# A change to a kernel

A Trainium2 kernel in raw Bass. Each change is traced through the code before it is run; then its result is given, and at the end why.

## The inputs

From the reference program:

~~~python
D_MODEL = 1024
BATCH = 1
SEQ = 512
DEPTH = 2
N_MIXERS = 2
N_LRU = (DEPTH + 1) // 2
N_FOX = DEPTH // 2
D_RNN = D_MODEL
LRU_BLOCKS = 16
LRU_BLOCK_DIM = D_RNN // LRU_BLOCKS
CONV_WIDTH = 4
LRU_C = 8.0
N_HEADS = 16
HEAD_DIM = D_MODEL // N_HEADS
Q_BLOCK = 128
D_FF = 4 * D_MODEL
EPS = 1e-6
NEG_INF = -1e30
N_A = DEPTH // 2
N_B = DEPTH - N_A
HEAD_DIM_2 = 64
N_HEADS_2 = D_MODEL // HEAD_DIM_2
N_META = 16
BLOCK = 128
PAD = BLOCK - N_META
D_DECAY_LORA = max(32, int(round(1.8 * D_MODEL ** 0.5 / 32)) * 32)
D_AAA_LORA = max(32, int(round(1.8 * D_MODEL ** 0.5 / 32)) * 32)
D_MV_LORA = max(32, int(round(1.3 * D_MODEL ** 0.5 / 32)) * 32)
D_GATE_LORA = max(32, int(round(0.6 * D_MODEL ** 0.8 / 32)) * 32)
D_FF_2 = int(math.ceil(8 * D_MODEL / 3 / 256)) * 256
CONV_WIDTH_2 = 3
GN_EPS = 64e-5
RMS_EPS = 1e-6
_drawn_inputs = setup_inputs
def setup_inputs(seed=0):
    out = dict(first_inputs(seed))
    for name, value in second_inputs(seed + 1).items():
        if name != "x":
            out[name + "_2"] = value
    return out
def setup_inputs(seed=0):
    import zlib
    import numpy as np
    out = dict(_drawn_inputs(seed))
    spreads = {}
    factors = {'mix_norm': 3.589,
     'lru_b_r': 4.889,
     'lru_b_i': 3.22,
     'fox_q_gain': 8.0,
     'fox_k_gain': 8.0,
     'norm_mix_g_2': 5.287,
     'norm_ffn_g_2': 5.079,
     'ffn_conv_b_2': 24.083,
     'rw_w1_2': 8.0,
     'rw_w2_2': 8.0,
     'rw_a0_2': 4.724,
     'rw_a1_2': 4.767,
     'rw_a2_2': 4.781,
     'rw_lnx_g_2': 64.0,
     'rw_lnx_b_2': 64.0,
     'kv_norm_g_2': 29.882,
     'final_norm_g_2': 8.089,
     'rw_kk_2': 2.825}
    for name, (base, spread) in spreads.items():
        noise = np.random.default_rng([zlib.crc32(name.encode()), seed]).standard_normal(out[name].shape)
        drawn = base * np.exp(spread * noise) if base else spread * noise
        out[name] = __import__('jax').numpy.asarray(drawn.astype(out[name].dtype))
    for name, factor in factors.items():
        out[name] = (out[name] * factor).astype(out[name].dtype)
    return out
~~~

## The kernel

This version passes the check below. Parts that the changes do not touch are left out, as marked.

~~~python
from contextlib import ExitStack
import concourse.bass as bass
from concourse import mybir
F32 = mybir.dt.float32
ALU = mybir.AluOpType
ACT = mybir.ActivationFunctionType
AX = mybir.AxisListType.X
P = 128
D = 1024
KT = D // P
SEQ = 512
META = 16
TOK = SEQ + META
# ... lines 14 to 24 left out
RING = 4
KC = 11
GW = 256
NB = 4
# ... lines 29 to 33 left out
        self.base = {}
    def add(self, name, readers):
        self.base[name] = len(self.readers)
        self.readers += readers
    def read_out(self, g):
        return sum(r == self.readers[g] for r in self.readers[:g + 1])
class Weights:
    def __init__(self):
        self.units = []
        self.base = {}
    def add(self, name, units):
        self.base[name] = len(self.units)
        self.units += units
    def landed(self, u):
        return 16 * sum(len(self.units[v][0]) for v in range(u % RING, u + 1, RING))
# ... lines 49 to 52 left out
def plan_product(k, name, src, cols, readers, kc=None):
    rows = src.shape[0]
    nk = tiles(rows)
    kc = kc or min(nk, KC)
    groups = []
    for c0, c1 in cols:
        for c in range(c0, c1, GW):
            groups.append((c, min(GW, c1 - c)))
    nt = sum(tiles(w) for _, w in groups)
    if isinstance(readers, str):
        readers = [readers] * nt
    norm, k.norm_due = k.norm_due, None
    head = tiles(groups[0][1]) if norm else nt
    k.psum.add(name, readers[:head])
    if norm:
        k.psum.add(norm, ["act"])
        k.psum.readers += readers[head:]
    k.norm_in[name] = (norm, head)
    units, done = [], k.psum.base[name]
    for n, (c, w) in enumerate(groups):
        if norm and n == 1:
            done += 1
        for k0 in range(0, nk, kc):
            nkk = min(kc, nk - k0)
            copies = []
            full = min(rows - k0 * P, nkk * P) // P
            if full:
                copies.append((0, P, 0, full, w, src[k0 * P:(k0 + full) * P, c:c + w].rearrange("(t p) n -> p t n", p=P)))
            if full < nkk:
                left = rows - (k0 + full) * P
                copies.append((0, left, full, full + 1, w, src[(k0 + full) * P:rows, c:c + w].rearrange("(t p) n -> p t n", t=1)))
            last = k0 + nkk == nk
            if last:
                done += tiles(w)
                free = ("full", done)
            else:
                k.n_used += 1
                free = ("used", k.n_used)
            units.append((copies, free))
    k.weights.add(name, units)
    k.products[name] = (rows, nk, kc, groups)
# ... lines 94 to 96 left out
def product(pe, k, name, rhs, ready, after=None, width=None):
    rows, nk, kc, groups = k.products[name]
    g = k.psum.base[name]
    u = k.weights.base[name]
    first = True
    for c, w in groups:
        nt = tiles(w)
        for k0 in range(0, nk, kc):
            nkk = min(kc, nk - k0)
            pe.wait_ge(k.w_landed[u % RING], k.weights.landed(u))
            slot = k.ring[:, u % RING]
            for j in range(nt):
                m = min(P, w - j * P)
                if k0 == 0:
                    take(pe, k, g + j)
                bank = k.pp[(g + j) % NB]
                for kk in range(nkk):
                    kt = k0 + kk
                    kp = min(P, rows - kt * P)
                    if first and j == 0:
                        ready(kt)
                    for h in range(2):
                        r = rhs(kt, h)
                        mm = pe.matmul(bank[0:m, h, 0:r.shape[1]], slot[0:kp, kk, j * P:j * P + m], r,
                                       start=kt == 0, stop=kt == nk - 1)
                if k0 + nkk == nk:
                    mm.then_inc(k.full, 1)
                elif j == nt - 1:
                    mm.then_inc(k.used, 1)
            u += 1
        g += nt
        if first and k.norm_in[name][0]:
            sum_squares(pe, k, k.norm_in[name][0])
            g += 1
        first = False
        if after:
            after(g)
def take(pe, k, g):
    if g >= NB:
        o = g - NB
        pe.wait_ge(k.read[k.psum.readers[o]], k.psum.read_out(o))
def filled(eng, k, g):
    eng.wait_ge(k.full, g + 1)
# ... lines 140 to 144 left out
def freed(k, g, ins):
    ins.then_inc(k.read[k.psum.readers[g]], 1)
ONE, TWO, SEVEN, SIX, FOUR, FIVE, THREE = range(7)
class Steps:
    def __init__(self, sem, base):
        self.sem, self.base = sem, base
# ... lines 151 to 158 left out
def plan_seven(k, name, src, pairs, row0=0, nk=None, s1_apart=True):
    nk = nk or tiles(src.shape[0])
    norm, k.norm_due = k.norm_due, None
    one = ["act"] + ["dve"] * 6
# ... lines 163 to 170 left out
    for n, (c1, c2) in enumerate(pairs):
# ... lines 172 to 176 left out
        else:
            for c, odd, i in ((c1, 0, SIX if s1_apart else FIVE), (c1, 1, SIX), (c2, 0, SEVEN), (c2, 1, FOUR)):
                half = rows[:, c:c + GW].rearrange("(t q p) n -> q p t n", q=2, p=P)[odd]
# ... lines 180 to 191 left out
def block_landed(eng, k, name, n, block):
    u = k.weights.base[name]
    u += 2 * n + block // 2 if k.sevens[name][2] else 4 * n + block
    eng.wait_ge(k.w_landed[u % RING], k.weights.landed(u))
def product_seven(pe, k, name, X, S, T, hw, ready, summed, turned=False, ahead=None, apart=False):
    pairs, nk, whole, norm = k.sevens[name]
    half = nk // 2
    for n in range(len(pairs)):
        a11, a12, a21, a22 = weight_blocks(k, name, n)
        s1, s2, s4 = S[:3]
        stationary = {ONE: a11, TWO: a12, SEVEN: S[3] if len(S) > 3 else a21, SIX: s2, FOUR: a22, FIVE: a11 if s1 is None else s1, THREE: s4}
        moving = {ONE: X[:, 0:nk:2, 0:hw], TWO: X[:, 1:nk:2, 0:hw], SEVEN: in_place(X, T, 0, half, hw), SIX: T[1], FOUR: T[2],
# ... lines 204 to 219 left out
        if n == 0 and not apart:
# ... lines 221 to 223 left out
            for kk in range(half):
                for i in (ONE, TWO):
# ... lines 226 to 228 left out
                    if kk == half - 1:
                        mm.then_inc(k.full, 1)
            if norm:
                sum_squares(pe, k, norm)
        for i in todo:
# ... lines 234 to 241 left out
            mm.then_inc(k.full, 1)
# ... lines 243 to 247 left out
    if part in (0, "a21"):
# ... lines 249 to 251 left out
    if part in (0, "s2"):
# ... lines 253 to 266 left out
def input_sums(dve, X, T, a, b, hw, parts, done, which=(0, 1, 2, 3)):
# ... lines 268 to 284 left out
def combine(dve, k, name, n, t, u, hw, add, before=None, middle=None, late=None, early=None):
    before = before or (lambda e, q, w: None)
# ... lines 287 to 320 left out
        self.sem, self.each, self.base = sem, each, each * before
# ... lines 322 to 330 left out
class Quarters:
    def __init__(self, k, name, src, columns, X, inputs, sums, temps):
        self.k, self.name, self.X, self.inputs, self.buffers, self.temps = k, name, X, inputs, sums, temps
        self.last = len(k.psum.readers) - 1
        before, k.n_quarters = k.n_quarters, k.n_quarters + len(columns)
        self.products = Count(k.quarter_products, 26, before)
        self.sums = Count(k.quarter_weight_sums, 28, before)
        self.moves = Count(k.quarter_moves, MOVES, before)
        self.copies = Count(k.quarter_copies, COPIES, before)
# ... lines 340 to 344 left out
        for n, c in enumerate(columns):
            for j in ORDER:
                copies = []
# ... lines 348 to 354 left out
    def landed(self, eng, n, j):
        u = self.unit(n, j)
        eng.wait_ge(self.k.w_landed[u % RING], self.k.weights.landed(u))
# ... lines 358 to 712 left out
def halves(ap):
    return ap.rearrange("p (h n) -> p h n", h=2)
def build(nc, A, out):
# ... lines 716 to 719 left out
    k.psum, k.weights, k.products, k.n_used = Psum(), Weights(), {}, 0
    with ExitStack() as ctx:
# ... lines 722 to 726 left out
        k.pp = [ctx.enter_context(nc.psum_tensor(f"pp{i}", [P, 2, 512], F32)) for i in range(NB)]
        k.bank = [k.pp[i // 2][:, i % 2, :] for i in range(8)]
# ... lines 729 to 743 left out
        k.ring = k.arena[:, 0:RING * KC * GW].rearrange("p (s t n) -> p s t n", s=RING, t=KC)
# ... lines 745 to 760 left out
        k.w_landed = [sem(f"w_landed{i}") for i in range(RING)]
        k.used = sem("w_used")
        k.full = sem("psum_full")
# ... lines 764 to 855 left out
    at, k.col, copies = 0, {}, []
    for name, ap, parts in param_rows(k.A):
        n = ap.shape[0] // P
        for i, part in enumerate(parts):
# ... lines 860 to 879 left out
def load_rows(eng, k, copies):
    for c in copies:
        landed = k.rows_landed if c[0] == 0 else k.rest_landed
        if len(c) == 4:
            t, r, m, src = c
            eng.dma_start(k.prow[r:r + m, t, :], src).then_inc(landed, 16)
        else:
            t, r, m, src, h = c
            eng.dma_start(k.prow[r:r + 1, t, h * HD:(h + 1) * HD], src).then_inc(landed, 16)
# ... lines 889 to 902 left out
def load_weights(sp, k, first, last):
    for u in range(first, last):
        copies, _ = k.weights.units[u]
        if u in k.hold:
            sp.wait_ge(k.hold[u][0], k.hold[u][1])
        if u >= RING:
            free = k.weights.units[u - RING][1]
            if isinstance(free[0], str):
                sp.wait_ge(k.full if free[0] == "full" else k.used, free[1])
# ... lines 912 to 914 left out
        for p0, p1, t0, t1, w, src in copies:
            sp.dma_start(k.ring[p0:p1, u % RING, t0:t1, 0:w], src).then_inc(k.w_landed[u % RING], 16)
# ... lines 917 to 957 left out
        def keep(at, op, base, pattern, row, fill=0.0):
# ... lines 959 to 977 left out
def stage_turn_inputs(k):
# ... lines 979 to 982 left out
    def pe(e):
        e.wait_ge(k.made, IDENT_MADE)
        for t in range(4):
# ... lines 986 to 990 left out
            mm.then_inc(k.full, 1)
        take(e, k, gp)
        e.wait_ge(k.rows_landed, 16 * first_rows(k))
        e.transpose(k.pp[gp % NB][:, 0, 0:P], k.prow[:, 0, :], k.ident[:, :]).then_inc(k.full, 1)
# ... lines 995 to 999 left out
        mm.then_inc(k.full, 1)
# ... lines 1001 to 1017 left out
def turn_other_rows(pe, k):
# ... lines 1019 to 1022 left out
        mm = pe.transpose(k.pp[g % NB][:, 0, (t - 1) * P:t * P], k.prow[:, t, :], k.ident[:, :])
    mm.then_inc(k.full, 1)
def sum_squares(pe, k, name):
    n, hw = k.norms[name]
# ... lines 1027 to 1033 left out
        mm = pe.matmul(k.pp[g % NB][:, h, 0:hw], k.ones[:, :], k.sq[:, 1, h * hw:(h + 1) * hw], start=False, stop=True)
    mm.then_inc(k.full, 1)
def turn_roots(pe, k, name, spans, tail=False):
# ... lines 1037 to 1039 left out
        mm = pe.transpose(k.pp[g % NB][0:b - a, t // 4, t % 4 * P:(t % 4 + 1) * P], k.rs[:, a:b], k.ident[:, :])
# ... lines 1041 to 1044 left out
    mm.then_inc(k.full, 1)
def keep_roots(dve, k, name, spans, tail=False):
# ... lines 1047 to 1051 left out
    full = [t for t, (a, b) in enumerate(spans) if b - a == P]
# ... lines 1053 to 1062 left out
    g, hw = k.psum.base[name], k.norms[name][1]
# ... lines 1064 to 1066 left out
def stage_scale(k, gains, t0, outs=None, square=False, late=False, last=False):
# ... lines 1068 to 1072 left out
    hw = W // 2
# ... lines 1074 to 1079 left out
    def scale(e, f):
        was_read(e, k, src[f])
        for gain, o, ready in zip(gains, outs, (k.h_ready, k.kvn_ready)):
            e.tensor_scalar(o[:, f, t0:TOK], k.x[:, f, t0:TOK], pcol(k, gain, f), None, ALU.mult).then_inc(ready, 1)
# ... lines 1084 to 1127 left out
    hw = (TOK - t0) // 2
    return lambda kt, h: src[:, kt, t0 + h * hw:t0 + (h + 1) * hw]
def h_wait(pe, k, base):
    return lambda kt: pe.wait_ge(k.h_ready, base + kt + 1)
def residual(k, name, t0, scaled=False):
    g = k.psum.base[name]
    hw = (TOK - t0) // 2
# ... lines 1135 to 1164 left out
def residual_adds(k, name, n, t0, hw, product=None, last=True):
# ... lines 1166 to 1176 left out
    def add(e, q, w, y, op, g):
        x = quarter(q)
        ins = e.tensor_tensor(x, x, y, op)
        if g is None:
            ins.then_inc(k.x_written, 1)
        else:
            freed(k, g, ins)
        then(e, q)
# ... lines 1185 to 1200 left out
def by_token(k, q, hw, t0=0):
    return k.rs[:, t0 + q[1] * hw:t0 + (q[1] + 1) * hw].rearrange("p (o n) -> p o n", o=1).to_broadcast([P, 2, hw])
def stage_lru(k):
    t0, hw = META, SEQ // 2
# ... lines 1205 to 1218 left out
    xb, xc, r, i, T, gate = k.xb, k.xc, k.lr, k.li, k.lT, k.lgate
# ... lines 1220 to 1226 left out
    def pe(e):
        product(e, k, "lru_x", h_tile(k, t0), h_wait(e, k, hb))
        turn_other_rows(e, k)
        e.wait_ge(k.wri_loaded, 64)
        for f in range(KT):
            e.wait_ge(conv, f + 1)
            for j in range(2):
# ... lines 1234 to 1238 left out
                mm.then_inc(k.full, 1)
# ... lines 1240 to 1246 left out
    def act(e):
# ... lines 1248 to 1273 left out
        for f in range(KT):
            was_read(e, k, gg + f)
            e.activation(gate[:, f, :], gate[:, f, :], ACT.Gelu_apprx_tanh).then_inc(gelu, 1)
# ... lines 1277 to 1279 left out
    def dve(e):
# ... lines 1281 to 1306 left out
        def gated(f):
            e.wait_ge(gelu, f + 1)
            e.tensor_tensor(gate[:, f, :], gate[:, f, :], xc[:, f, :], ALU.mult).then_inc(y_s, 1)
# ... lines 1310 to 1343 left out
def stage_mlp(k, l):
    t0, hw = META, SEQ // 2
# ... lines 1346 to 1352 left out
    at = NF * SEQ
    X = k.h[:, :, 1 + t0:1 + TOK]
    inputs = [k.work(at + i * 2 * hw, 2, hw) for i in range(18)]
    sums = [k.work(at + (18 + i) * 2 * hw, 2, GW) for i in range(6)] + [k.ring[:, i, KT:KT + 2, :] for i in (2, 3)]
# ... lines 1357 to 1364 left out
    t, u, product = (k.ring[:, i, KT:KT + 2, 0:hw] for i in range(3))
# ... lines 1366 to 1374 left out
    def pe(e):
        def ready(i, kk):
            if i in (ONE, TWO):
                e.wait_ge(k.h_ready, hb + 2 * kk + i + 1)
            elif i in NEEDS:
                tu_s.wait(e, 4 * kk + NEEDS[i])
# ... lines 1381 to 1408 left out
        return e.activation(block(n, i, h), tiled(bank), ACT.Relu, scale=sign)
# ... lines 1410 to 1428 left out
    def dve(e):
        def up_add(n):
            def add(e, q, w, y, op, g):
                f = pair_tile(q, n)
                ins = e.tensor_tensor(hid[:, f:f + 2, q[1] * hw:(q[1] + 1) * hw], w, y, op)
                if g is None:
                    ins.then_inc(made, 1)
                else:
                    freed(k, g, ins)
            return add
        combine(e, k, up, 0, t, u, hw, up_add(0), early=lambda e: quarters_inputs(e, q, 0),
                middle=lambda e: weight_sums(e, k, up, 1, Su, up_s, 0))
# ... lines 1441 to 1458 left out
        for name, sums in zip(downs, (down_s, down_sb)):
            for n in range(2):
                before, add = residual_adds(k, name, n, t0, hw, product, last=name == downs[1])
                turn = name == downs[0] and n == 1
# ... lines 1463 to 1486 left out
def product_tokens(pe, k, name, stationary, ready):
    groups, spans, n = k.products[name]
    g, u = k.psum.base[name], k.weights.base[name]
    for c in groups:
        pe.wait_ge(k.w_landed[u % RING], k.weights.landed(u))
        for j, (a, b) in enumerate(spans):
# ... lines 1493 to 1498 left out
            if j % 2 or j == len(spans) - 1:
                mm.then_inc(k.full, 1)
# ... lines 1501 to 1518 left out
def stage_fox(k):
    t0, hw = META, SEQ // 2
# ... lines 1521 to 1539 left out
    at = 0
# ... lines 1541 to 1563 left out
    T = [k.ring[:, 0:KH, KT + i, 0:hw] for i in range(3)]
# ... lines 1565 to 1572 left out
    X = k.h[:, :, 1 + t0:1 + TOK]
# ... lines 1574 to 1588 left out
    def pe(e):
        product(e, k, "fox_f", h_tile(k, t0), h_wait(e, k, hb))
        def sums(n):
            for j in range(4):
# ... lines 1593 to 1598 left out
                mm.then_inc(k.full, 1)
# ... lines 1600 to 1615 left out
        def scores(n):
            for j, (i, bank, b0, c0) in enumerate(blocks):
# ... lines 1618 to 1621 left out
                mm = e.matmul(b, q[:, n // 2, n % 2, i * P:K_], kT[:, n // 2, n % 2, 0:K_], start=b0 == 0, stop=True,
                              skip_group_check=True)
                if j != 1:
                    mm.then_inc(s_full, 1)
        def turn(n):
# ... lines 1627 to 1634 left out
        def values(f):
# ... lines 1636 to 1640 left out
            for kb in range(4):
                for p in range(2):
                    h = 2 * f + p
                    mm = e.matmul(k.bank[6 + f % 2][p * HD:(p + 1) * HD, kb * P:SEQ], v[:, kb, h * HD:(h + 1) * HD],
                                  pT[:, h % 3, put[kb]:put[kb] + SEQ - kb * P], start=kb == 0, stop=kb == 3,
                                  skip_group_check=True)
# ... lines 1647 to 1660 left out
    def act(e):
# ... lines 1662 to 1669 left out
        def roots(n):
            for j in range(4):
# ... lines 1672 to 1675 left out
                freed(k, g, e.activation(halves(rsq[:, t % 2, 0:SEQ]), k.pp[g % NB][:, :, 0:hw], ACT.Ln,
# ... lines 1677 to 1699 left out
        def v_scaled(n):
            for q, i in (((0, 0), TWO), ((1, 0), FOUR), ((1, 1), None), ((0, 1), THREE)):
# ... lines 1702 to 1705 left out
                for t in (2 * q[1], 2 * q[1] + 1):
                    part = v[:, t, v_col(n, q):v_col(n, q) + GW]
                    e.activation(part, part, ACT.Copy, scale=k.small[:, 50 + t:51 + t]).then_inc(v_s, 1)
# ... lines 1709 to 1715 left out
        def exps(n):
            for j, (i, bank, b0, c0) in enumerate(blocks):
# ... lines 1718 to 1723 left out
        def copies(n):
            for j, (bank, pairs, c0, c1) in enumerate(turns):
# ... lines 1726 to 1730 left out
        for n in range(HEADS + 2):
            if n < HEADS:
                exps(n)
            if 0 <= n - 2 < HEADS:
                copies(n - 2)
# ... lines 1736 to 1738 left out
    def dve(e):
        g = k.psum.base["fox_f"]
        filled(e, k, g)
        freed(k, g, e.tensor_tensor(halves(zf[0:HEADS, :]), k.pp[g % NB][0:HEADS, :, 0:hw], halves(k.rs[0:HEADS, 0:SEQ]), ALU.mult))
# ... lines 1743 to 1751 left out
            def add(e, quarter, w, y, op, g):
                f = (4 * n + (0 if quarter[0] else 2)) % 8
                out = raw[:, f:f + 2, quarter[1] * hw:(quarter[1] + 1) * hw]
                ins = e.tensor_tensor(out, w, y, op)
                if g is None:
                    link(e, k, ins)
                else:
                    freed(k, g, ins)
                    was_read(e, k, g)
                ins = e.tensor_tensor(out, out, by_token(k, quarter, hw), ALU.mult)
                if quarter[1]:
                    ins.then_inc(scaled_s, 1)
            return add
        def v_add(n):
            def add(e, quarter, w, y, op, g):
                t, c = 2 * quarter[1], v_col(n, quarter)
                ins = e.tensor_tensor(v[:, t:t + 2, c:c + GW], w, y, op)
                if g is None:
                    ins.then_inc(v_raw, 1)
                else:
                    freed(k, g, ins)
# ... lines 1773 to 1781 left out
        def normed(n):
            for t in range(4 * n, 4 * n + 4):
# ... lines 1784 to 1790 left out
                else:
                    for p in range(2):
                        rows = slice(p * HD, (p + 1) * HD)
# ... lines 1794 to 1817 left out
        def maxima(n):
            for j, (i, bank, b0, c0) in enumerate(blocks):
# ... lines 1820 to 1825 left out
        def scale(n):
            e.wait_ge(e_s, 4 * n + 4)
            link(e, k, e.reciprocal(rt[:, 4 * n:4 * n + 4], tot[:, 4 * n:4 * n + 4]))
            for j, (i, bank, b0, c0) in enumerate(blocks):
# ... lines 1830 to 1864 left out
        qin_s.wait(e, 1)
        e.tensor_copy(in_place(X, T, 0, KH, hw), Tq[3]).then_inc(diff_s, 1)
        e.wait_ge(qk_s, 3 * KT)
        e.memset(causal[:, 0:3 * P], 0.0).then_inc(causal_s, 1)
        e.tensor_copy(causal[:, 3 * P:4 * P], k.mask_le[:, :]).then_inc(causal_s, 1)
        e.wait_ge(t_full, 3 * HEADS)
        e.memset(k.h[:, :, 0:1], 0.0).then_inc(zero, 1)
        e.wait_ge(zero, 5)
    x_before = list(k.x_before)
# ... lines 1874 to 1879 stand in the diff
    NG = D // GW
    n_norm = k.n_norm
    k.n_norm += 1
    norm = f"norm{n_norm}"
    order = k.norm_order[norm] = len(k.norm_order)
    k.norms[norm] = (n_norm, hw)
    src = k.x_before = list(k.x_ready)
    k.psum.add(norm, ["act"])
    plan_product(k, "rw_k0", A["rw_wk_2"][0], [(0, 2 * GW)], "act")
    plan_product(k, "rw_k1", A["rw_wk_2"][0], [(2 * GW, D)], "act")
    VALUES = ("rw_va", "rw_vb")
    for n, name in enumerate(VALUES):
        plan_seven(k, name, A["rw_wv_2"][0], [(2 * n * GW + GW, 2 * n * GW)])
        k.psum.add(f"rw_ksum{n}", ["dve"] * 4)
    plan_product(k, "rw_g1", A["rw_g1_2"][0], [(0, 160)], "act")
    k.psum.add("rw_low", ["act"])
    low_done = k.psum.base["rw_low"] + 1
    k.weights.add("rw_low", [([(0, P, 0, KT, HD, A[f"rw_{n}1_2"][0].rearrange("(t p) n -> p t n", p=P))], ("full", low_done))
                             for n in "wa"])
    k.psum.add("rw_up", ["act"] * (2 * KT))
    k.weights.add("rw_up", [([(i * HD, (i + 1) * HD, 0, 1, GW, A[f"rw_{n}2_2"][0][:, u * GW:(u + 1) * GW].rearrange(
        "(t p) n -> p t n", t=1)) for i, n in enumerate("wa")], ("full", low_done + 4 * (u + 1))) for u in range(NG)])
    BONUS = ((), (0, 1), (2, 3), (4, 5, 6, 7))
    for u in range(NG):
        plan_product(k, f"rw_r{u}", A["rw_wr_2"][0], [(u * GW, (u + 1) * GW)], "act")
        for f in BONUS[u]:
            k.psum.add(f"rw_bonus{f}", ["dve"])
    B = k.psum.base
# ... lines 1908 to 1915 left out
    mg = k.rw_mg = k.work(6 * KT * TOK + 4 * TOK, 2, TOK)
    both = k.sq[:, 0, :]
# ... lines 1918 to 1925 left out
    spare = [k.arena[:, (i * KC + KT) * GW:(i * KC + KT) * GW + TOK] for i in range(RING)]
# ... lines 1927 to 1932 left out
    (rooted, h_s, xx_s, mix_s, kk_s, sqk_s, root_s, kn_s, cum_s, ex_s, m_s, rk_s, fin_s, bb_s, rest_s) = (
# ... lines 1934 to 1938 left out
    k.rw_bonus = [B[f"rw_bonus{f}"] for f in range(KT)]
    k.rw_last_r = B[f"rw_r{NG - 1}"] + 1
# ... lines 1941 to 1943 left out
    def r_tile(f):
        return B[f"rw_r{f // 2}"] + f % 2
    def sum_tile(f):
        return B[f"rw_ksum{f // 4}"] + f % 4
    def k_tile(f):
        return B[f"rw_k{f // 4}"] + f % 4
    def nth(i, f):
        return KT + 2 * f + i - 3 if i in (3, 4) else f
    def mixed(i, f):
        if i == 0:
            return xm[:, f, :]
        if i == 1:
            return xv[:, f, :]
        return xm[:, (nth(i, f) + 8) % 12, :] if i < IN_RING else h[:, f, :]
    def low_weight(u, i, kt):
        return k.ring[:, (u + i) % RING, kt, 0:HD]
    def up_tile(i, f):
        return B["rw_up"] + 2 * f + i
    def moving(i):
        return lambda kt, half: mixed(i, kt)[:, half * hw:(half + 1) * hw]
    def pe(e):
        def ready(i):
            return lambda kt: e.wait_ge(mix_s, KT * i + kt + 1)
        def pair_sum(g, t):
            take(e, k, g)
            for half in range(2):
                mm = e.matmul(k.pp[g % NB][:, half, 0:hw], k.pair[:, :], t[:, half * hw:(half + 1) * hw], start=True, stop=True)
            mm.then_inc(k.full, 1)
        def sum_apart():
            g = B[norm]
            take(e, k, g)
            for j in (2, 0, 1):
# ... lines 1976 to 1979 left out
                for half in range(2):
                    mm = e.matmul(k.pp[g % NB][:, half, 0:hw], k.ones[:, :], k.sq[:, j, half * hw:(half + 1) * hw],
                                  start=j == 2, stop=j == 1)
            mm.then_inc(k.full, 1)
        def first_half():
            u, g = k.weights.base["rw_k0"], B["rw_k0"]
            for i in range(2):
                e.wait_ge(k.w_landed[(u + i) % RING], k.weights.landed(u + i))
            for f in range(4):
                take(e, k, g + f)
            for kt in range(KT):
                e.wait_ge(mix_s, kt + 1)
                for f in range(4):
                    w = k.ring[:, (u + f // 2) % RING, kt, f % 2 * P:(f % 2 + 1) * P]
                    for half in range(2):
# ... lines 1995 to 2000 stand in the diff
        def ready_value(i, kk):
            if i in (ONE, TWO):
                e.wait_ge(mix_s, KT + 2 * kk + i + 1)
            elif i in NEEDS:
                tv_s.wait(e, NEEDS[i])
        for n, summed in enumerate((summed_a, summed_b)):
            product_seven(e, k, VALUES[n], xv, Sv, Tv, hw, ready_value, summed)
# ... lines 2008 to 2014 stand in the diff
        take(e, k, g)
        for kt in range(KT):
            e.wait_ge(mix_s, 3 * KT + 2 * kt + 2)
            for half in range(2):
                for i in range(2):
                    mm = e.matmul(k.pp[g % NB][i * HD:(i + 1) * HD, half, 0:hw], low_weight(u, i, kt), moving(3 + i)(kt, half),
                                  start=kt == 0, stop=kt == KT - 1)
            if kt == 1:
                mm.then_inc(low_s, 1)
        mm.then_inc(k.full, 1)
        was_read(e, k, g)
        for u in range(NG):
            w = k.weights.base["rw_up"] + u
            e.wait_ge(k.w_landed[w % RING], k.weights.landed(w))
            for j in range(2):
                for i in range(2):
                    take(e, k, up_tile(i, 2 * u + j))
                for half in range(2):
                    for i in range(2):
                        r = slice(i * HD, (i + 1) * HD)
                        mm = e.matmul(k.pp[up_tile(i, 2 * u + j) % NB][:, half, 0:hw], k.ring[r, w % RING, 0, j * P:(j + 1) * P],
                                      both[r, half * hw:(half + 1) * hw], start=True, stop=True)
                        if half:
                            mm.then_inc(k.full, 1)
        for u in range(NG):
            product(e, k, f"rw_r{u}", moving(5), ready(5) if u == 0 else lambda kt: None)
            for f in BONUS[u]:
                e.wait_ge(rk_s, f + 1)
                pair_sum(B[f"rw_bonus{f}"], rk[:, f % 4, :])
    def act(e):
# ... lines 2045 to 2050 left out
        g = B[norm]
        filled(e, k, g)
        freed(k, g, e.activation(halves(k.rs[:, :]), k.pp[g % NB][:, :, 0:hw], ACT.Ln, bias=k.small[:, 40:41], scale=1.0 / D))
        was_read(e, k, g)
        e.activation(k.rs[:, :], k.rs[:, :], ACT.Exp, scale=-0.5).then_inc(rooted, 1)
        def read(g, o):
            filled(e, k, g)
            freed(k, g, e.copy(halves(o), k.pp[g % NB][:, :, 0:hw]))
# ... lines 2059 to 2073 left out
            squared(f)
        keep_first(e, k, VALUES[0], 0, t, hw)
        for f in range(4, KT):
            squared(f)
        for f in range(4):
            rooted_sum(f)
        was_read(e, k, seventh(k, VALUES[0], 0, THREE))
        keep_first(e, k, VALUES[1], 0, t, hw)
        for f in range(4, KT):
# ... lines 2083 to 2092 stand in the diff
        freed(k, g, e.copy(halves(both[HD:P, :]), k.pp[g % NB][HD:P, :, 0:hw]))
        for f in range(KT):
            e.wait_ge(mix_s, 5 * KT + f + 1)
            for i, (o, b) in enumerate(((s, "rw_w0"), (a, "rw_a0"))):
                g = up_tile(i, f)
                filled(e, k, g)
                freed(k, g, e.activation(halves(o[:, f, :]), k.pp[g % NB][:, :, 0:hw], ACT.Sigmoid, bias=pcol(k, b, f)))
        e.wait_ge(kn_s, KT)
        e.wait_ge(rest_s, 1)
# ... lines 2102 to 2112 left out
    def dve(e):
# ... lines 2114 to 2119 left out
        def mix(i, f):
# ... lines 2121 to 2123 left out
            if 2 <= i < IN_RING:
# ... lines 2125 to 2127 left out
                elif n < KT + 12:
                    filled(e, k, B["rw_g1"] + 1)
                else:
                    e.wait_ge(low_s, 1)
            e.scalar_tensor_tensor(mixed(i, f), xx[:, f, :], pcol(k, f"rw_mix{PARAM[ORDER[i]]}", f), h[:, f, :],
                                   ALU.mult, ALU.add).then_inc(mix_s, 1)
        def floored(f):
# ... lines 2135 to 2138 left out
            freed(k, g, e.tensor_scalar(halves(spare[f % 4]), k.pp[g % NB][:, :, 0:hw], 1e-24, None, ALU.max))
# ... lines 2140 to 2155 left out
        e.wait_ge(mix_s, 2 * KT)
# ... lines 2157 to 2161 left out
            def add(e, q, w, y, op, g):
                f = pair_tile(q, n)
                ins = e.tensor_tensor(v[:, f:f + 2, q[1] * hw:(q[1] + 1) * hw], w, y, op)
                if g is None:
                    ins.then_inc(v_s, 1)
                else:
                    freed(k, g, ins)
# ... lines 2169 to 2211 left out
        def bonus(f):
            g = B[f"rw_bonus{f}"]
# ... lines 2214 to 2216 left out
            freed(k, g, e.tensor_tensor(halves(kn[:, f, :]), k.pp[g % NB][:, :, 0:hw], halves(v[:, f, :]), ALU.mult))
# ... lines 2218 to 2261 left out
def stage_rwkv_chunks(k):
# ... lines 2263 to 2271 left out
    at = 0
# ... lines 2273 to 2289 left out
    at = k.h0
# ... lines 2291 to 2300 left out
    def cols(i, f, c, before=0, n=CH):
# ... lines 2302 to 2306 left out
    bank = [k.bank[2 * (k.rw_bonus[f] % NB) + i] for f in (6, 7, 5, 4) for i in range(2)]
# ... lines 2308 to 2315 left out
    def narrow(b, at=0):
# ... lines 2317 to 2325 left out
    def pe(e):
# ... lines 2327 to 2341 left out
        def turn(c, g):
# ... lines 2343 to 2546 left out
    def act(e):
# ... lines 2548 to 2583 left out
        def join_first():
            filled(e, k, k.rw_last_r)
            for f0, f1 in ((0, G), (G, KT - 1), (KT - 1, KT)):
                e.wait_ge(k.rw_inputs, f1)
                e.wait_ge(k.rw_b, f1)
                for p in range(2):
                    for i, src in enumerate((K_, B_) if p else (B_, K_)):
                        e.copy(BKs[rows(p), f0:f1, i, :], X5[rows(p), src, f0:f1, 0:CH]).then_inc(bk_s, 1)
        def join(c):
# ... lines 2593 to 2596 left out
            for p in range(2):
                for i, src in enumerate((K_, B_) if p else (B_, K_)):
# ... lines 2599 to 2689 left out
    k.rw_done = (yc_s, 2 * NCH)
    return Stage(pe, act, dve, pool)
def stage_rwkv_out(k):
    hw = TOK // 2
    y, yb, mg = k.rw_s, k.rw_y, k.rw_mg
    NG = D // GW
    w_g2 = k.A["rw_g2_2"][0]
    for f in range(4):
        k.psum.add(f"rw_mean{f}", ["dve"])
# ... lines 2699 to 2705 stand in the diff
            if f < KT:
                k.psum.add(f"rw_mean{f}", ["dve"])
    plan_seven(k, "rw_o", k.A["rw_wo_2"][0], [(2 * n * GW + GW, 2 * n * GW) for n in range(2)])
    B = k.psum.base
    sq_s, root_s, y_s = (k.sem("gn_" + n) for n in ("square", "root", "gated"))
    KH = KT // 2
    o_s, t_s = weight_steps(k, 2), input_steps(k, 4 * KH)
    T = [k.work(i * KH * hw, KH, hw) for i in range(3)]
    t, u_ = (k.work(3 * KH * hw + i * 2 * hw, 2, hw) for i in range(2))
    rs = k.work(KT * TOK, 4, TOK)
    sq = k.work(KT * TOK + 4 * TOK, 4, TOK)
    S = [k.work(2 * KT * TOK + i * KH * GW, KH, GW) for i in range(3)]
    gate = k.rw_a
    def pe(e):
        e.wait_ge(k.rw_done[0], k.rw_done[1])
        def total(g, src):
            take(e, k, g)
# ... lines 2723 to 2735 stand in the diff
        def ready(i, kk):
            if i in (ONE, TWO):
                e.wait_ge(y_s, 2 * kk + i + 1)
            elif i in NEEDS:
                t_s.wait(e, 4 * kk + NEEDS[i])
        product_seven(e, k, "rw_o", y, S, T, hw, ready, o_s)
    def act(e):
        e.preload_act_table_set("natural_log_exp_and_others")
        e.wait_ge(k.rw_done[0], k.rw_done[1])
        def square(f):
            was_read(e, k, B[f"rw_mean{f}"])
            if f >= 4:
                filled(e, k, B[f"rw_var{f - 4}"])
# ... lines 2749 to 2751 left out
        for u in range(NG):
            for f in (2 * u, 2 * u + 1):
                g = B[f"rw_var{f}"]
# ... lines 2755 to 2757 left out
                freed(k, g, e.activation(halves(rs[:, f % 4, :]), k.pp[g % NB][:, :, 0:hw], ACT.Ln, bias=k.small[:, 41:42],
# ... lines 2759 to 2761 left out
            for j in range(2):
                g = B[f"rw_g2{u}"] + j
                filled(e, k, g)
                freed(k, g, e.copy(halves(gate[:, 2 * u + j, :]), k.pp[g % NB][:, :, 0:hw]))
# ... lines 2766 to 2770 left out
    def dve(e):
        def centre(f):
            g = B[f"rw_mean{f}"]
            filled(e, k, g)
            yf = halves(y[:, f, :])
            freed(k, g, e.scalar_tensor_tensor(yf, k.pp[g % NB][:, :, 0:hw], -1.0 / HD, yf, ALU.mult, ALU.add))
        def finish(f):
            yf = y[:, f, :]
            was_read(e, k, B[f"rw_mean{f}"])
# ... lines 2780 to 2782 left out
            was_read(e, k, B[f"rw_g2{f // 2}"] + f % 2)
            e.tensor_tensor(yf, yf, gate[:, f, :], ALU.mult).then_inc(y_s, 1)
# ... lines 2785 to 2794 left out
        for n in range(2):
            for part in range(2):
                if n == 0:
                    weight_sums(e, k, "rw_o", 0, S, o_s, part)
# ... lines 2799 to 2804 left out
def stage_ffn(k, l):
    t0, first_out, lead = (LAST0, META, 0) if l else (0, 0, 2)
    N_IN, N_OUT = TOK - t0, TOK - first_out
    hw, hd = N_IN // 2, N_OUT // 2
# ... lines 2809 to 2816 left out
    at = 0
# ... lines 2818 to 2830 left out
    X = k.h[:, :, 1 + t0:TOK + 1]
# ... lines 2832 to 2838 left out
    def slot(n, gate, j):
        return 4 * (n % 2) + (0 if gate else 2) + j
    def channel(n, gate, j):
        return 2 * n + j + (0 if gate else NF)
    def pe(e):
        def ready(i, kk):
            if i in (ONE, TWO):
                e.wait_ge(k.h_ready, hb + 2 * kk + i + 1)
            elif i in NEEDS:
                tu_s.wait(e, 4 * kk + NEEDS[i])
# ... lines 2849 to 2853 left out
        product_seven(e, k, up, X, Su, Tu, hw, ready, up_s)
        product_seven(e, k, down, hid, Sd, Td, hd, ready_down, down_s)
    def act(e):
        def taps(n, gate):
            e.wait_ge(second if gate else first, n + 1)
            for j in range(2):
                if n >= 2:
                    e.wait_ge(hid_s, 2 * (n - 2) + j + 1)
                i, f = slot(n, gate, j), channel(n, gate, j)
# ... lines 2863 to 2878 left out
    def dve(e):
# ... lines 2880 to 2882 left out
            def add(e, q, w, y, op, g):
                i = slot(n, q[0], 0)
                o = ub[:, i:i + 2, lead + q[1] * hw:lead + (q[1] + 1) * hw]
                ins = e.tensor_tensor(o, w, y, op)
                if g is None:
                    link(e, k, ins)
                else:
                    freed(k, g, ins)
                    was_read(e, k, g)
                ins = e.tensor_tensor(o, o, by_token(k, q, hw), ALU.mult)
                if q[1]:
                    ins.then_inc(second if q[0] else first, 1)
            return add
        def taps(n, gate):
            for j in range(2):
                i, f = slot(n, gate, j), channel(n, gate, j)
                e.wait_ge(tap, 4 * n + (0 if gate else 2) + j + 1)
                e.wait_ge(second if gate else first, n + 1)
# ... lines 2901 to 2916 left out
        for n in range(2):
            before, add = residual_adds(k, down, n, first_out, hd)
            combine(e, k, down, n, td, ud, hd, add, before)
            if n == 0:
                for part in range(2):
                    weight_sums(e, k, down, 1, Sd, down_s, part)
    def pool(e):
        for g in before_stage:
            was_read(e, k, g)
        if lead:
            e.memset(ub[:, :, 0:lead], 0.0).then_inc(pad, 1)
        for n in range(NU):
            for j in range(2):
                e.wait_ge(silu, 2 * n + j + 1)
                e.wait_ge(conv, 4 * n + 2 + j + 1)
                e.tensor_tensor(hid[:, 2 * n + j, :], cv[:, slot(n, True, j), :], cv[:, slot(n, False, j), :],
# ... lines 2933 to 2939 stand in the diff
    pe.wait_ge(k.w_landed[(u + 3) % RING], k.weights.landed(u + 3))
    take(pe, k, g)
    for kt in range(KT):
        for c in range(4):
            mm = pe.matmul(k.pp[g % NB][c * TAIL:(c + 1) * TAIL, 0, 0:GW], stationary(kt, TOK - TAIL, TOK),
                           k.ring[:, (u + (1, 0, 3, 2)[c]) % RING, kt, 0:GW], start=kt == 0, stop=kt == KT - 1, skip_group_check=True)
    mm.then_inc(k.full, 1)
def read_tail(dve, k, name, v, scale):
# ... lines 2948 to 2950 left out
def stage_stick(k):
    hw = TOK // 2
    hb = k.h_base
    A = k.A
# ... lines 2955 to 2961 left out
    for u in range(2):
        unit = k.weights.base["sb_v0"] + u
        k.weights.units[unit] = (k.weights.units[unit][0], ("full", k.psum.base["sb_v_tail"] + 1))
# ... lines 2965 to 2967 left out
    B = k.psum.base
# ... lines 2969 to 2972 left out
    at = KT * TOK
# ... lines 2974 to 2980 left out
    T = [k.work(at - KT * TOK + i * KH * hw, KH, hw) for i in range(4)]
# ... lines 2982 to 3027 left out
    before = list(k.x_before)
# ... lines 3029 to 3037 left out
    def pe(e):
        def ready(base, sem, parts):
            def f(i, kk):
                if i in (ONE, TWO):
                    if sem is not None:
                        e.wait_ge(sem, base + 2 * kk + i + 1)
                else:
                    if i in NEEDS:
                        parts.wait(e, NEEDS[i])
            return f
        product_seven(e, k, "sb_q", X, S, Tq, hq, ready(hb, k.h_ready, q_in), q_sums)
        product_seven(e, k, "sb_k", kvn, S, T, hw, ready(0, k.kvn_ready, k_in), k_sums)
        turn_roots(e, k, "sb_roots", spans[:4], tail=True)
        product_seven(e, k, "sb_v0", Xv, Sv, Tv, 2 * P, ready(0, None, v_in), v_sums[0], turned=True)
        product_tail(e, k, "sb_v_tail", "sb_v0", lambda kt, a, b: kvn[:, kt, a:b])
        LOW = ((0, 0, 16, 272), (256, 1, 128, 272), (400, 2, 256, 272))
        HIGH = ((0, 0, 272, TOK), (256, 1, 272, TOK), (512, 2, 272, TOK), (768, 3, 384, TOK), (912, 4, 512, TOK))
        def score(u, i):
            n, parts = u // 2, HIGH if u % 2 else LOW
            c, b, t0, t1 = parts[i]
            r = slice(n % 2 * HD, (n % 2 + 1) * HD)
            key = b * P if b < 4 else TOK - TAIL - n // 4 * TAIL
            mm = e.matmul(zcols(u)[:, c:c + t1 - t0], kT[r, n // 2, key:key + P], q[r, n // 2, t0:t1],
                          start=c % 512 == 0, stop=False, skip_group_check=True)
# ... lines 3062 to 3077 left out
        def less(z, c, m, t):
            return e.matmul(z[:, c:c + t.shape[1]], m, t, start=False, stop=True, skip_group_check=True)
        def less_twice(z, c, t):
            return e.matmul(z[:, c:c + 288].rearrange("p (a n) -> p a n", a=2)[:, :, 128:144], nones[:, :],
                            t.rearrange("p (a n) -> p a n", a=1).to_broadcast([P, 2, 16]), start=False, stop=True,
                            skip_group_check=True)
# ... lines 3084 to 3098 left out
        def values(f):
# ... lines 3100 to 3102 left out
            for i, (b, c0, c1, o0) in enumerate(((0, 0, 256, 0), (1, 256, 400, 112), (2, 400, 416, 240), (0, 416, 672, 256),
                                                 (1, 672, 928, 256), (2, 928, 1184, 256), (3, 1184, 1328, 368),
                                                 (4, 1328, 1344, 496))):
                for p in range(2):
                    h = 2 * f + p
                    c = (h if b < 4 else h % 4) * HD
                    mm = e.matmul(ob[p * HD:(p + 1) * HD, o0:o0 + c1 - c0], v[:, b, c:c + HD],
                                  w[:, h % 3, c0:c1], start=i == 0, stop=i == 7, skip_group_check=True)
# ... lines 3111 to 3125 left out
        for p in range(2):
            r = slice(p * HD, (p + 1) * HD)
            for h in range(p, HEADS, 2):
                mm = e.matmul(ob[0:META, h * META:(h + 1) * META], kT[r, h // 2, 0:META], q[r, h // 2, 0:META],
                              start=h == 0, stop=False, skip_group_check=True)
            mm.then_inc(rows_s, 1)
            e.wait_ge(rows_s, p + 1)
        e.matmul(ob[0:META, 0:2 * P].rearrange("p (h t) -> p h t", t=META), k.ident[0:META, 0:META],
                 k.mask_lt[0:META, 0:META].rearrange("p (h t) -> p h t", h=1).to_broadcast([META, HEADS, META]),
                 start=False, stop=False, skip_group_check=True).then_inc(zm_s, 1)
        for n in range(HEADS):
# ... lines 3137 to 3150 left out
            if n == 0:
                e.wait_ge(zm_s, 2)
                e.matmul(ob[0:META, 0:2 * P], ntri[0:META, 0:META], sM[0:META, :], start=False, stop=True,
                         skip_group_check=True).then_inc(trim_s, 1)
# ... lines 3155 to 3184 left out
        for part, i in (((0, 0), TWO), ((1, 0), FOUR), ((1, 1), None), ((0, 1), THREE)):
# ... lines 3186 to 3234 left out
            def add(e, quarter, w, y, op, g):
                f, cols = pair_tile(quarter, n), slice(LAST0 + quarter[1] * hq, LAST0 + (quarter[1] + 1) * hq)
                ins = e.tensor_tensor(product_, w, y, op)
                if g is None:
                    link(e, k, ins)
                else:
                    freed(k, g, ins)
                    was_read(e, k, g)
                link(e, k, e.scalar_tensor_tensor(q[:, f:f + 2, cols], product_, HD ** -0.5, by_token(k, quarter, hq, LAST0),
                                                  ALU.mult, ALU.mult))
            return add
        def k_add(n):
            def add(e, quarter, w, y, op, g):
                f = pair_tile(quarter, n)
                out = kT[:, f:f + 2, quarter[1] * hw:(quarter[1] + 1) * hw]
                ins = e.tensor_tensor(out, w, y, op)
                if g is None:
                    link(e, k, ins)
                else:
                    freed(k, g, ins)
                    was_read(e, k, g)
                e.tensor_tensor(out, out, by_token(k, quarter, hw), ALU.mult)
            return add
        def v_add(n):
            def add(e, quarter, w, y, op, g):
                t, c = 2 * quarter[1], v_col(n, quarter)
                ins = e.tensor_tensor(v[:, t:t + 2, c:c + GW], w, y, op)
                if g is None:
                    ins.then_inc(v_added, 1)
                else:
                    freed(k, g, ins)
# ... lines 3266 to 3280 left out
        for part in range(2):
# ... lines 3282 to 3346 left out
    def pool(e):
# ... lines 3348 to 3353 left out
        e.affine_select(out=mask_tail, in_=mask_tail, compare_op=ALU.is_gt, fill=NEG, base=TAIL - META,
                        pattern=[[TAIL, 4], [1, META]], channel_multiplier=-1).then_inc(tail_s, 1)
        e.wait_ge(tail_s, 2)
        e.affine_select(out=mask_tail, in_=mask_tail, compare_op=ALU.is_ge, fill=NEG, base=META - TAIL,
                        pattern=[[-TAIL, 4], [0, META]], channel_multiplier=1).then_inc(tail_s, 2)
# ... lines 3359 to 3375 left out
def stage_store(k):
# ... lines 3377 to 3387 left out
    def pe(e):
        if norm:
# ... lines 3390 to 3400 left out
            mm.then_inc(k.full, 1)
        for t in range(4):
# ... lines 3403 to 3411 left out
            mm.then_inc(k.full, 1)
# ... lines 3413 to 3450 left out
    at = 0
# ... lines 3452 to 3508 left out
~~~

## The check

Each version is built for the chip and then run in the instruction-level simulator with its race detector on. The run must end, and the outputs must be finite and agree with the reference within bounds. A version can fail by a data race, a semaphore race, a deadlock, NaN or inf, wrong values, a read of memory that it has not written, or a refusal by the build. The simulator fills memory that was never written with NaN and refuses most reads of bytes that still belong to an earlier tile.

## Change 1, to the kernel above

~~~diff
--- before.py
+++ after.py
@@ -1874,6 +1874,8 @@
     plan_pairs(k, "fox_out", False)
     return Stage(pe, act, dve, pool)
 DECAY = 0.6065306597126334
+TAIL = 32
+TQ = TOK // 4
 def stage_rwkv_project(k):
     hw = TOK // 2
     A = k.A
@@ -1995,6 +1997,22 @@
                         mm = e.matmul(k.pp[(g + f) % NB][:, half, 0:hw], w, moving(0)(kt, half), start=kt == 0, stop=kt == KT - 1)
                     if kt == KT - 1:
                         mm.then_inc(k.full, 1)
+        def gate_first():
+            u, g = k.weights.base["rw_g1"], B["rw_g1"]
+            e.wait_ge(k.w_landed[u % RING], k.weights.landed(u))
+            take(e, k, g)
+            for kt in range(KT):
+                e.wait_ge(mix_s, 2 * KT + kt + 1)
+                for half in range(2):
+                    mm = e.matmul(k.pp[g % NB][:, half, 0:hw], k.ring[:, u % RING, kt, 0:P], moving(2)(kt, half),
+                                  start=kt == 0, stop=kt == KT - 1)
+            mm.then_inc(k.full, 1)
+            take(e, k, g + 1)
+            for kt in range(KT):
+                for c in range(4):
+                    mm = e.matmul(k.pp[(g + 1) % NB][c * TAIL:(c + 1) * TAIL, 0, 0:TQ], k.ring[:, u % RING, kt, P:P + TAIL],
+                                  mixed(2, kt)[:, c * TQ:(c + 1) * TQ], start=kt == 0, stop=kt == KT - 1, skip_group_check=True)
+            mm.then_inc(k.full, 1)
         sum_apart()
         first_half()
         product(e, k, "rw_k1", moving(0), lambda kt: None)
@@ -2008,7 +2026,7 @@
             for f in range(4 * n, 4 * n + 4):
                 e.wait_ge(sqk_s, f + 1)
                 pair_sum(sum_tile(f), squares[f % 4])
-        product(e, k, "rw_g1", moving(2), ready(2))
+        gate_first()
         u, g = k.weights.base["rw_low"], B["rw_low"]
         for i in range(2):
             e.wait_ge(k.w_landed[(u + i) % RING], k.weights.landed(u + i))
@@ -2083,10 +2101,11 @@
             rooted_sum(f)
         was_read(e, k, seventh(k, VALUES[1], 0, THREE))
         e.wait_ge(v_s, 2)
-        for j, m in enumerate((P, 32)):
-            g = B["rw_g1"] + j
-            filled(e, k, g)
-            freed(k, g, e.activation(halves(mg[0:m, j, :]), k.pp[g % NB][0:m, :, 0:hw], ACT.Sigmoid))
+        g = B["rw_g1"]
+        filled(e, k, g)
+        freed(k, g, e.activation(halves(mg[:, 0, :]), k.pp[g % NB][:, :, 0:hw], ACT.Sigmoid))
+        filled(e, k, g + 1)
+        freed(k, g + 1, e.activation(mg[:, 1, 0:TQ], k.pp[(g + 1) % NB][:, 0, 0:TQ], ACT.Sigmoid))
         g = B["rw_low"]
         filled(e, k, g)
         e.activation(halves(both[0:HD, :]), k.pp[g % NB][0:HD, :, 0:hw], ACT.Tanh)
@@ -2699,7 +2718,12 @@
     for u in range(NG):
         for f in (2 * u, 2 * u + 1):
             k.psum.add(f"rw_var{f}", ["act"])
-        plan_product(k, f"rw_g2{u}", w_g2, [(u * GW, (u + 1) * GW)], "act")
+        k.psum.add(f"rw_g2{u}", ["act"] * 2)
+        part = w_g2[:, u * GW:(u + 1) * GW]
+        copies = [(0, P, 0, 1, GW, part[0:P].rearrange("(t p) n -> p t n", t=1))]
+        for c in range(4):
+            copies.append((c * TAIL, (c + 1) * TAIL, 1, 2, GW, part[P:P + TAIL].rearrange("(t p) n -> p t n", t=1)))
+        k.weights.add(f"rw_g2{u}", [(copies, ("full", k.psum.base[f"rw_g2{u}"] + 2))])
         if u == 0:
             k.hold[k.weights.base["rw_g20"]] = k.rw_done
         for f in (2 * u + 4, 2 * u + 5):
@@ -2723,13 +2747,31 @@
             for h in range(2):
                 mm = e.matmul(k.pp[g % NB][:, h, 0:hw], k.pair[:, :], src[:, h * hw:(h + 1) * hw], start=True, stop=True)
             mm.then_inc(k.full, 1)
+        def gate(u):
+            w, g = k.weights.base[f"rw_g2{u}"], B[f"rw_g2{u}"]
+            e.wait_ge(k.w_landed[w % RING], k.weights.landed(w))
+            for j in range(2):
+                take(e, k, g + j)
+                for h in range(2):
+                    e.matmul(k.pp[(g + j) % NB][:, h, 0:hw], k.ring[:, w % RING, 0, j * P:(j + 1) * P],
+                             mg[:, 0, h * hw:(h + 1) * hw], start=True, stop=False)
+            for turn in range(2):
+                for j in range(2):
+                    for h in range(2):
+                        c = 2 * h + (j + turn) % 2
+                        r = slice(c * TAIL, (c + 1) * TAIL)
+                        mm = e.matmul(k.pp[(g + j) % NB][:, h, c % 2 * TQ:(c % 2 + 1) * TQ],
+                                      k.ring[r, w % RING, 1, j * P:(j + 1) * P], mg[r, 1, 0:TQ],
+                                      start=False, stop=turn == 1, skip_group_check=True)
+                    if turn:
+                        mm.then_inc(k.full, 1)
         for f in range(4):
             total(B[f"rw_mean{f}"], y[:, f, :])
         for u in range(NG):
             for f in (2 * u, 2 * u + 1):
                 e.wait_ge(sq_s, f + 1)
                 total(B[f"rw_var{f}"], sq[:, f % 4, :])
-            product(e, k, f"rw_g2{u}", lambda kt, h: mg[0:(P, 32)[kt], kt, h * hw:(h + 1) * hw], lambda kt: None)
+            gate(u)
             for f in (2 * u + 4, 2 * u + 5):
                 if f < KT:
                     total(B[f"rw_mean{f}"], y[:, f, :])
@@ -2933,7 +2975,6 @@
                                 ALU.mult).then_inc(hid_s, 1)
     plan_pairs(k, down, False)
     return Stage(pe, act, dve, pool)
-TAIL = 32
 def product_tail(pe, k, name, first, stationary):
     g, u = k.psum.base[name], k.weights.base[first]
     pe.wait_ge(k.w_landed[(u + 2) % RING], k.weights.landed(u + 2))
~~~

### Trace

1. The diff, hunk by hunk.
   - `TAIL = 32` moves up; `TQ = TOK // 4` = 132 is new.
   - `gate_first` is added to the projection's PE code: tiles `rw_g1` and `rw_g1`+1, ring slot `u % RING`, `mixed(2, kt)`, `mix_s`, `k.full`.
   - Its call replaces `product(e, k, "rw_g1", ...)`.
   - ACT reads tile g whole into `mg[:, 0, :]` and tile g+1 `[:, 0, 0:TQ]` into `mg[:, 1, 0:TQ]`.
   - `rw_g2{u}` is planned by hand: two "act" tiles and one unit of five copies.
   - `gate(u)` replaces the product: two double-bank tiles, a K=128 pass, then eight K=32 matmuls.
   - The late `TAIL` is removed.

2. Names. Does the inner `def gate(u)` hide `gate = k.rw_a`? It is local to `pe`; `act` and `dve` still see the outer buffer. `TAIL` and `TQ` are module globals set before any stage is called. `ready` is still used by `ready(5)`. This closes.

3. `gate_first` counts. The plan `[(0, 160)]` gives one group of width 160, `tiles(160)` = 2, and one unit freed at ("full", base+2). The new code increments `full` once per tile, so twice. The order take(g), fill g, take(g+1), fill g+1 is that of `product`. The waits are `mix_s` 17, 18, ..., 24 for kt 0, 1, ..., 7, the same as `ready(2)`. The g+1 loop reads `mixed(2, kt)` with no wait, after 24 was met on this queue.

4. Can DVE overwrite `mixed(2, kt)` early? The slots are (f+8)%12 = 8..11, 0..3. For i = 3 and 4, n runs 8..23, and n = 12..19 reuses those slots behind `filled(e, k, B["rw_g1"] + 1)`. That increment sits on the last matmul, c=3 and kt=7. The Trainium skill's TensorE page says matmuls complete in program order, so every read is done. This closes.

5. Values in tile g+1. For c=0 the output is partitions 0:32 and tokens 0:132; c=1 gives 32:64 and 132:264; c=3 gives 96:128 and 396:528. The stationary is columns 128:160 for K=128. Each c has `start=kt == 0`; does one start clear another's bits? The PSUM page gives the zero region as bank × quadrants written, and each c is its own quadrant. The four starts are independent, and all 128 partitions × 132 columns are written. The output bases 0/32/64/96 match the column tiles.

6. ACT. `filled(e, k, g)` and `filled(e, k, g + 1)`, each followed by `freed`, give two "act" reads as planned. The read `[:, 0, 0:TQ]` covers exactly the bytes of step 5. The write to `mg[:, 1, 0:132]` newly touches partitions 32..127. `mg` is `work(6 * KT * TOK + 4 * TOK, 2, TOK)`, a full-partition allocation starting at element 27456. The printed out-stage buffers end at 2·8·528 + 3·4·256 = 11520, clear of it. The chunk stage's views are left out.

7. Weight plan. `w_g2` is 160 rows (0.6·256 = 153.6, rounded to 160). The copies are rows 0:128 to t=0, and rows 128:160 to partitions 0:32, 32:64, 64:96 and 96:128 at t=1. The source `[32, 256]` as `(t p) n` with t=1 is `[32, 1, 256]`, matching `ring[p0:p1, slot, 1:2, 0:256]`. `landed` sums 16 × copies, here 80 for this unit, plus its slot's older units. It asks for the full total of every copy issued so far on that semaphore, so no partial completion can meet it. Slot reuse follows `free`; the hold on `rw_g20` still stands before units g21..g23 on the SP queue.

8. Psum numbering in the out stage: means 0..3, var 4, 5, g20 = 6, 7, mean 8, 9, var 10, 11, g21 = 12, 13, mean 14, 15, var 16, 17, g22 = 18, 19, var 20, 21, g23 = 22, 23. The PE order is the same. `gate` increments full for j=0 and then j=1 in turn 1, so `filled(g)` and `filled(g+1)` are met by their own tiles, and the unit's `base+2` comes after its last ring read.

9. Can the earlier take(g+1) deadlock, since g is not yet filled? It needs the read of g-3: tile 3 (mean3), 9 (mean5), 15 (mean7), 19 (g22, j=1). Tile 19 is read by ACT before var 20. The means are read by DVE `centre`, which waits only for its own mean. A cycle needs `centre(3)` behind `finish(0)`, `centre(5)` behind `finish(2)`, or `centre(7)` behind `finish(4)`. The DVE driver lines 2785 to 2794 are left out, so this is not fully closed. The PE sequence emits means 4 and 5 straight after g20, which fits finishing 0, 1 and centring 4, 5.

10. Arithmetic of `gate`. The first pass, K=128, N=264, `start=True`, sets the bits of columns 0:264 in each bank h. Turn 0: j=0 uses c=0 (bank h0, columns 0:132) and c=2 (h1, 0:132); j=1 uses c=1 and c=3, columns 132:264. Turn 1 gives j=0 c=1, 3 and j=1 c=0, 2. Each j thus gets all four quarters once. Token quarter c lies in half c//2 at offset (c%2)·132, which the column slice gives. `start=False` adds onto set bits. The contraction rows of `ring[r, ..., 1, ...]` and `mg[r, 1, ...]` are ranks 128..159 in both. The values are right.

11. Row tiles. The PSUM page warns that two TensorE writes from different row tiles into one bank × quadrant collide. With A = tile g and B = tile g+1, the order is row0→A0, row2→A1, row1→B0, row3→B1, row1→A0, row3→A1, row0→B0, row2→B1. Neighbours never share a bank. Can row1→A0 overlap row0→A0? It must follow row1→B0 through the same row group, and that matmul was issued after row0→A0. Equal widths and in-order start and end put row0→A0 ahead of it. Row3→A1 follows row3→B1 likewise; row0→B0 and row2→B1 wait behind row1→A0 and row3→A1 by pc-monotone starts, and their previous writers row1→B0 and row3→B1 ended before those. The first K=128 matmuls occupy every row group. No semaphore stands between the turns, however, while `stage_stick` puts `e.wait_ge(rows_s, p + 1)` between its two row tiles in one bank. A checker that asks for a semaphore would object here; how strict the detector is cannot be seen.

12. Group flags. The K=128 matmul opens with `stop=False` and no skip, and the closing ones carry `skip_group_check=True` over half of its columns. Would a group stay open? In `stage_stick`, `values` closes with `stop=i == 7` on 16 columns only and is then read, so stop is not needed on every column; there, though, the opener skips the check too. This stays a residual risk, since the Trainium skill does not say how groups are tracked.

13. Legality. K=32 operands both start at partition 0/32/64/96, a row tile the TensorE page allows; the outputs start at partition 0 with M=128, N=132, inside one bank.

14. Weighing. Counts, slots, values and ring lifetimes all agree. The riskiest new access is the turn-1 write into a bank that another row tile wrote in turn 0. It is held off by the ordering `c = 2 * h + (j + turn) % 2` together with in-order matmul completion. The open group and the missing semaphore are possible refusals, not established ones. The forecast is a pass.

Verdict before the run: it passes the check (chance of passing: 66 in 100).

### Result

The version failed with a data race.

~~~text
PsumBankConflict: PSUM bank conflict (core 0): PE WRITE(pp3) and the earlier PE WRITE(pp3) both use PSUM bank 6, partitions 0-31, and nothing orders them: the earlier instruction is PE instruction #6040 and engine PE is only synchronized with PE instructions through #6031. PSUM collision: two Tensor Engine matmuls from different row tiles (stationary operands at SBUF partitions 0 and 32, tiling mode 32x128) write the same PSUM bank quadrant (partitions 0-127 and 0-127) without ordering. The PE array runs different row tiles of one tiling mode concurrently; on trn2 this is NRT error 1004 (PSUM_COLLISION) at 4 or more fp32 columns per matmul and silently wrong sums at 1-2 columns.
Prior Instruction I-9464 :  PE Matmult out=[dt.float32@pp3_set:[[1024, 128], [1, 132]]] in=[dt.float32@arena_set+43480:[[44232, 32], [1, 132]], dt.float32@arena_set+256:[[44232, 32], [1, 128]]] start_tensor_calc=False stop_tensor_calc=False tile_size=(32, 128) tile_position=(0, 0) 
Current Instruction I-9468 :  PE Matmult out=[dt.float32@pp3_set+132:[[1024, 128], [1, 132]]] in=[dt.float32@arena_set+1458904:[[44232, 32], [1, 132]], dt.float32@arena_set+1415680:[[44232, 32], [1, 128]]] start_tensor_calc=False stop_tensor_calc=True tile_size=(32, 128) tile_position=(32, 0) 
~~~

## Why change 1 failed

Another version passed the same check. Against the failing version:

~~~diff
--- before.py
+++ after.py
@@ -1875,7 +1875,6 @@
     return Stage(pe, act, dve, pool)
 DECAY = 0.6065306597126334
 TAIL = 32
-TQ = TOK // 4
 def stage_rwkv_project(k):
     hw = TOK // 2
     A = k.A
@@ -2010,8 +2009,8 @@
             take(e, k, g + 1)
             for kt in range(KT):
                 for c in range(4):
-                    mm = e.matmul(k.pp[(g + 1) % NB][c * TAIL:(c + 1) * TAIL, 0, 0:TQ], k.ring[:, u % RING, kt, P:P + TAIL],
-                                  mixed(2, kt)[:, c * TQ:(c + 1) * TQ], start=kt == 0, stop=kt == KT - 1, skip_group_check=True)
+                    mm = e.matmul(k.pp[(g + 1) % NB][c * TAIL:(c + 1) * TAIL, 0, 0:hw], k.ring[:, u % RING, kt, P:P + TAIL],
+                                  moving(2)(kt, c % 2), start=kt == 0, stop=kt == KT - 1, skip_group_check=True)
             mm.then_inc(k.full, 1)
         sum_apart()
         first_half()
@@ -2105,7 +2104,7 @@
         filled(e, k, g)
         freed(k, g, e.activation(halves(mg[:, 0, :]), k.pp[g % NB][:, :, 0:hw], ACT.Sigmoid))
         filled(e, k, g + 1)
-        freed(k, g + 1, e.activation(mg[:, 1, 0:TQ], k.pp[(g + 1) % NB][:, 0, 0:TQ], ACT.Sigmoid))
+        freed(k, g + 1, e.activation(mg[:, 1, 0:hw], k.pp[(g + 1) % NB][:, 0, 0:hw], ACT.Sigmoid))
         g = B["rw_low"]
         filled(e, k, g)
         e.activation(halves(both[0:HD, :]), k.pp[g % NB][0:HD, :, 0:hw], ACT.Tanh)
@@ -2755,16 +2754,12 @@
                 for h in range(2):
                     e.matmul(k.pp[(g + j) % NB][:, h, 0:hw], k.ring[:, w % RING, 0, j * P:(j + 1) * P],
                              mg[:, 0, h * hw:(h + 1) * hw], start=True, stop=False)
-            for turn in range(2):
-                for j in range(2):
-                    for h in range(2):
-                        c = 2 * h + (j + turn) % 2
-                        r = slice(c * TAIL, (c + 1) * TAIL)
-                        mm = e.matmul(k.pp[(g + j) % NB][:, h, c % 2 * TQ:(c % 2 + 1) * TQ],
-                                      k.ring[r, w % RING, 1, j * P:(j + 1) * P], mg[r, 1, 0:TQ],
-                                      start=False, stop=turn == 1, skip_group_check=True)
-                    if turn:
-                        mm.then_inc(k.full, 1)
+            for j in range(2):
+                for h in range(2):
+                    r = slice((2 * j + h) * TAIL, (2 * j + h + 1) * TAIL)
+                    mm = e.matmul(k.pp[(g + j) % NB][:, h, 0:hw], k.ring[r, w % RING, 1, j * P:(j + 1) * P],
+                                  mg[r, 1, 0:hw], start=False, stop=True)
+                mm.then_inc(k.full, 1)
         for f in range(4):
             total(B[f"rw_mean{f}"], y[:, f, :])
         for u in range(NG):
~~~

Rule, from the message and the Trainium skill's PSUM page: two matmuls from different row tiles of one tiling mode must not write one PSUM bank and quadrant unless software orders them.

In `gate(u)`, `c = 2 * h + (j + turn) % 2` gives j=0, h=0 the value c=0 in turn 0 and c=1 in turn 1. I-9464 takes `ring[r, ...]` from partition 0 and writes pp3 columns 0:132. Four matmuls later I-9468 takes it from partition 32 (1415680 = 32·44232 + 256) and writes columns 132:264. Both are 32x128 tiles in bank 6 over all 128 output rows. Disjoint columns do not help, and no wait stands between the turns.

The repair cures this. `r = slice((2 * j + h) * TAIL, ...)` gives each of the four banks exactly one K=32 matmul. The `gate_first` and `Sigmoid` hunks make that possible: quadrant c now holds token half `c % 2`, 264 wide, so quadrant 2j+h holds half h.

On a chip, overlapping writes of this kind give error 1004 at this width. Whether a gap of four matmuls lets these overlap was not run, and no page settles it.

The trace in hindsight. Step 11 went wrong. It found the exact pair, "row1→A0 overlap row0→A0", then closed it with "It must follow row1→B0 through the same row group" and in-order ends. That derives safety from pipeline timing. The TensorE page lets matmuls of different row tiles run concurrently, starting about 4 ns apart, and one matmul's drain overlaps the next one's fill, so following row1→B0 in a row group does not mean starting after row0→A0 has finished writing. The PSUM page leaves the ordering of row tiles in one bank to software.

The printed contrast was already quoted there: `e.wait_ge(rows_s, p + 1)` between two row tiles in `stage_stick`. `gate(u)` has no such wait, yet step 14 called the order sufficient.

Step 12's group-flag doubt was not what the message reported. The passing version still opens with `stop=False`, but closes over the full `0:hw` with `stop=True`.

To carry over. When a change splits a contraction into K=32 row tiles, list for each PSUM bank and quadrant the start partitions of all stationary operands that write it. Two different ones in one tiling mode need a semaphore wait or an explicit drain between them; issue distance, in-order completion and disjoint columns do not replace it.
